# Reordering of the attention heads, the za gate projections and the merge and chunk stages in the layer schedule

A Trainium2 kernel in Tile, reviewed for correctness before it was run.

## The reference

~~~python
import math
import jax, jax.numpy as jnp
from jax import lax
import numpy as np
D_MODEL = 1024
BATCH = 1
SEQ = 256
DEPTH = 2
GDN_HEADS = 8
GDN_DK = 128
GDN_DV = 128
GDN_QK = GDN_HEADS * GDN_DK
GDN_WIDTH = GDN_HEADS * GDN_DV
GDN_CONV_CH = 2 * GDN_QK + GDN_WIDTH
CONV_WIDTH = 5
CHUNK = 64
DIFF_HEADS = 8
DIFF_DH = 64
DIFF_DV = 2 * DIFF_DH
DIFF_QK = DIFF_HEADS * 2 * DIFF_DH
DIFF_WIDTH = DIFF_HEADS * DIFF_DV
Q_BLOCK = 128
ROPE_THETA = 500000.0
ROPE_DIM = DIFF_DH // 4
EPS = 1e-6
_SEG = (GDN_QK, GDN_QK, GDN_WIDTH, 4 * GDN_HEADS, GDN_WIDTH,
        DIFF_QK, DIFF_QK, DIFF_WIDTH, DIFF_WIDTH, D_MODEL, D_MODEL)
N_IN = sum(_SEG)
SPLIT_IDX = tuple(sum(_SEG[:i + 1]) for i in range(len(_SEG) - 1))
kernel_name = "hybrid_gdn_diffattn_gated_merge_encoder"
def rmsnorm(x, w):
    xf = x.astype(jnp.float32)
    y = xf * lax.rsqrt(jnp.mean(xf * xf, axis=-1, keepdims=True) + EPS)
    return y.astype(x.dtype) * w
def l2norm(x):
    return x * lax.rsqrt(jnp.sum(x * x, axis=-1, keepdims=True) + EPS)
def short_conv(x, w):
    pad = CONV_WIDTH // 2
    return lax.conv_general_dilated(
        x, w[:, None, :].astype(x.dtype), window_strides=(1,), padding=[(pad, pad)],
        dimension_numbers=("NWC", "WIO", "NWC"), feature_group_count=x.shape[-1])
def chunk_gated_delta(q, k, v, g, beta):
    f32 = jnp.float32
    q, k, v, g, beta = (t.astype(f32) for t in (q, k, v, g, beta))
    bsz, nh, seq, dk = k.shape
    dv = v.shape[-1]
    nc = seq // CHUNK
    q = q * dk ** -0.5
    kb = k * beta[..., None]
    vb = v * beta[..., None]
    rs = lambda t: t.reshape(bsz, nh, nc, CHUNK, t.shape[-1])
    q, k, kb, vb = rs(q), rs(k), rs(kb), rs(vb)
    g = jnp.cumsum(g.reshape(bsz, nh, nc, CHUNK), axis=-1)
    lower = jnp.tril(jnp.ones((CHUNK, CHUNK), dtype=bool))
    strict = jnp.tril(jnp.ones((CHUNK, CHUNK), dtype=bool), -1)
    gdiff = g[..., :, None] - g[..., None, :]
    decay = jnp.where(lower, jnp.exp(jnp.where(lower, gdiff, 0.0)), 0.0)
    L = jnp.where(strict, jnp.einsum('bhncd,bhnmd->bhncm', kb, k) * decay, 0.0)
    eye = jnp.eye(CHUNK, dtype=f32)
    T = lax.linalg.triangular_solve(eye + L, jnp.broadcast_to(eye, L.shape),
                                    left_side=True, lower=True, unit_diagonal=True)
    u = jnp.einsum('bhncm,bhnme->bhnce', T, vb)
    w = jnp.einsum('bhncm,bhnmd->bhncd', T, kb * jnp.exp(g)[..., None])
    qk = jnp.where(lower, jnp.einsum('bhncd,bhnmd->bhncm', q, k) * decay, 0.0)
    def step(state, inp):
        q_c, k_c, u_c, w_c, g_c, qk_c = inp
        v_new = u_c - jnp.einsum('bhcd,bhde->bhce', w_c, state)
        o = (jnp.einsum('bhcd,bhde->bhce', q_c * jnp.exp(g_c)[..., None], state)
             + jnp.einsum('bhcm,bhme->bhce', qk_c, v_new))
        g_last = g_c[..., -1]
        state = (state * jnp.exp(g_last)[..., None, None]
                 + jnp.einsum('bhcd,bhce->bhde', k_c * jnp.exp(g_last[..., None] - g_c)[..., None], v_new))
        return state, o
    xs = tuple(jnp.moveaxis(t, 2, 0) for t in (q, k, u, w, g, qk))
    state0 = jnp.zeros((bsz, nh, dk, dv), f32)
    _, o = lax.scan(step, state0, xs)
    return jnp.moveaxis(o, 0, 2).reshape(bsz, nh, seq, dv)
def gated_delta_branch(q, k, v, ab, z, conv_w, a_log, dt_bias, norm_w):
    bsz, seq, _ = q.shape
    f32 = jnp.float32
    qkv = jax.nn.silu(short_conv(jnp.concatenate([q, k, v], axis=-1), conv_w))
    q, k, v = jnp.split(qkv, (GDN_QK, 2 * GDN_QK), axis=-1)
    heads = lambda t, d: t.reshape(bsz, seq, GDN_HEADS, d).transpose(0, 2, 1, 3).astype(f32)
    q = l2norm(heads(q, GDN_DK))
    k = l2norm(heads(k, GDN_DK))
    v = heads(v, GDN_DV)
    ab = ab.reshape(bsz, seq, 4, GDN_HEADS).transpose(2, 0, 3, 1).astype(f32)
    beta = jax.nn.sigmoid(ab[:2])
    g = (-jnp.exp(a_log.astype(f32))[:, None, :, None]
         * jax.nn.softplus(ab[2:] + dt_bias.astype(f32)[:, None, :, None]))
    o_fwd = chunk_gated_delta(q, k, v, g[0], beta[0])
    flip = lambda t: jnp.flip(t, axis=2)
    o_bwd = flip(chunk_gated_delta(flip(q), flip(k), flip(v), flip(g[1]), flip(beta[1])))
    o = rmsnorm(o_fwd + o_bwd, norm_w.astype(f32))
    o = o.transpose(0, 2, 1, 3).reshape(bsz, seq, GDN_WIDTH).astype(z.dtype)
    return o * jax.nn.silu(z)
def partial_rope(t, cos, sin):
    half = ROPE_DIM // 2
    c = cos[:, :, None, None, :].astype(t.dtype)
    s = sin[:, :, None, None, :].astype(t.dtype)
    x1 = t[..., :half]
    x2 = t[..., half:ROPE_DIM]
    return jnp.concatenate([x1 * c - x2 * s, x2 * c + x1 * s, t[..., ROPE_DIM:]], axis=-1)
def diff_attention_branch(q, k, v, z, cos, sin, lam_params, subln_w, lambda_init):
    bsz, seq, _ = q.shape
    f32 = jnp.float32
    q = partial_rope(q.reshape(bsz, seq, DIFF_HEADS, 2, DIFF_DH), cos, sin) * (DIFF_DH ** -0.5)
    k = partial_rope(k.reshape(bsz, seq, DIFF_HEADS, 2, DIFF_DH), cos, sin)
    q = q.transpose(3, 0, 2, 1, 4)
    k = k.transpose(3, 0, 2, 1, 4)
    v = v.reshape(bsz, seq, DIFF_HEADS, DIFF_DV).transpose(0, 2, 1, 3)
    lp = lam_params.astype(f32)
    lam = jnp.exp(jnp.sum(lp[0] * lp[1])) - jnp.exp(jnp.sum(lp[2] * lp[3])) + lambda_init
    n_blk = seq // Q_BLOCK
    qb = q.reshape(2, bsz, DIFF_HEADS, n_blk, Q_BLOCK, DIFF_DH).transpose(3, 0, 1, 2, 4, 5)
    def attend(q_blk):
        s = jnp.einsum('nbhqd,nbhkd->nbhqk', q_blk, k).astype(f32)
        p = jax.nn.softmax(s, axis=-1)
        a = p[0] - lam * p[1]
        return jnp.einsum('bhqk,bhkd->bhqd', a.astype(v.dtype), v)
    o = lax.map(attend, qb)
    o = o.transpose(1, 2, 0, 3, 4).reshape(bsz, DIFF_HEADS, seq, DIFF_DV)
    o = rmsnorm(o, subln_w) * (1.0 - lambda_init)
    o = o.transpose(0, 2, 1, 3).reshape(bsz, seq, DIFF_WIDTH)
    return o * jax.nn.silu(z)
def setup_inputs(seed: int = 0) -> dict:
    key = jax.random.key(seed)
    ks = jax.random.split(key, 16)
    f32 = jnp.float32
    x = jax.random.normal(ks[0], (BATCH, SEQ, D_MODEL), f32)
    positions = (jnp.arange(SEQ, dtype=jnp.int32)[None, :]
                 + jax.random.randint(ks[1], (BATCH, 1), 0, 4096, dtype=jnp.int32))
    norm_w = 1.0 + 0.02 * jax.random.normal(ks[2], (DEPTH, D_MODEL), f32)
    w_in = jax.random.normal(ks[3], (DEPTH, D_MODEL, N_IN), f32) * D_MODEL ** -0.5
    conv_w = jax.random.normal(ks[4], (DEPTH, CONV_WIDTH, GDN_CONV_CH), f32) * CONV_WIDTH ** -0.5
    a_log = jnp.log(jax.random.uniform(ks[5], (DEPTH, 2, GDN_HEADS), f32, 1.0, 16.0))
    dt = jnp.exp(jax.random.uniform(ks[6], (DEPTH, 2, GDN_HEADS), f32, math.log(1e-3), math.log(1e-1)))
    dt_bias = dt + jnp.log(-jnp.expm1(-dt))
    gdn_norm_w = 1.0 + 0.02 * jax.random.normal(ks[7], (DEPTH, GDN_DV), f32)
    diff_lambda = 0.1 * jax.random.normal(ks[8], (DEPTH, 4, DIFF_DH), f32)
    diff_subln_w = 1.0 + 0.02 * jax.random.normal(ks[9], (DEPTH, DIFF_DV), f32)
    w_pa = jax.random.normal(ks[10], (DEPTH, GDN_WIDTH, D_MODEL), f32) * GDN_WIDTH ** -0.5
    w_pb = jax.random.normal(ks[11], (DEPTH, DIFF_WIDTH, D_MODEL), f32) * DIFF_WIDTH ** -0.5
    w_out = jax.random.normal(ks[12], (DEPTH, D_MODEL, D_MODEL), f32) * D_MODEL ** -0.5
    final_norm_w = 1.0 + 0.02 * jax.random.normal(ks[13], (D_MODEL,), f32)
    return {"x": x, "positions": positions, "norm_w": norm_w, "w_in": w_in, "conv_w": conv_w,
            "a_log": a_log, "dt_bias": dt_bias, "gdn_norm_w": gdn_norm_w,
            "diff_lambda": diff_lambda, "diff_subln_w": diff_subln_w, "w_pa": w_pa,
            "w_pb": w_pb, "w_out": w_out, "final_norm_w": final_norm_w}
def reference(x, positions, norm_w, w_in, conv_w, a_log, dt_bias, gdn_norm_w,
              diff_lambda, diff_subln_w, w_pa, w_pb, w_out, final_norm_w):
    inv_freq = ROPE_THETA ** (-(jnp.arange(0, ROPE_DIM, 2, dtype=jnp.float32) / ROPE_DIM))
    angles = positions.astype(jnp.float32)[..., None] * inv_freq
    cos, sin = jnp.cos(angles), jnp.sin(angles)
    for l in range(DEPTH):
        h = rmsnorm(x, norm_w[l])
        proj = h @ w_in[l]
        (q_a, k_a, v_a, ab_a, z_a, q_b, k_b, v_b, z_b,
         gate_a, gate_b) = jnp.split(proj, SPLIT_IDX, axis=-1)
        y_a = gated_delta_branch(q_a, k_a, v_a, ab_a, z_a, conv_w[l], a_log[l], dt_bias[l], gdn_norm_w[l])
        lambda_init = 0.8 - 0.6 * math.exp(-0.3 * l)
        y_b = diff_attention_branch(q_b, k_b, v_b, z_b, cos, sin, diff_lambda[l], diff_subln_w[l], lambda_init)
        merged = (jax.nn.sigmoid(gate_a) * (y_a @ w_pa[l])
                  + jax.nn.sigmoid(gate_b) * (y_b @ w_pb[l]))
        x = x + merged @ w_out[l]
    return rmsnorm(x, final_norm_w)
_drawn_inputs = setup_inputs
def setup_inputs(seed=0):
    import zlib
    import numpy as np
    out = dict(_drawn_inputs(seed))
    spreads = {}
    factors = {'norm_w': 2.785,
     'gdn_norm_w': 6.407,
     'diff_lambda': 3.625,
     'diff_subln_w': 8.0,
     'final_norm_w': 2.739}
    for name, (base, spread) in spreads.items():
        noise = np.random.default_rng([zlib.crc32(name.encode()), seed]).standard_normal(out[name].shape)
        drawn = base * np.exp(spread * noise) if base else spread * noise
        out[name] = __import__('jax').numpy.asarray(drawn.astype(out[name].dtype))
    for name, factor in factors.items():
        out[name] = (out[name] * factor).astype(out[name].dtype)
    return out
~~~

## The kernel before

This version passed the check below.

Parts that the change does not touch are left out, as marked.

~~~python
import math
from contextlib import ExitStack, nullcontext
import concourse.bass as bass
import concourse.tile as tile
from concourse import mybir
from concourse._compat import with_exitstack
F32 = mybir.dt.float32
F32R = mybir.dt.float32r
I32 = mybir.dt.int32
AF = mybir.ActivationFunctionType
ALU = mybir.AluOpType
AX = mybir.AxisListType
PSUM = bass.MemoryType.PSUM
DRAM = bass.MemoryType.DRAM
P = 128
DM = 1024
KT = DM // P
SEQ = 256
NM = SEQ // P
DEPTH = 2
NH = 8
TAPS = 5
DH = 64
RD = 8
EPS = 1e-6
HP = None
WARM = 1
BIG = -1.0e30
INV_FREQ = [
# ... lines 30 to 38 left out
TWO_PI_A = 6.28125
TWO_PI_B = 1.93500518798828125e-3
TWO_PI_C = 2.0 * math.pi - TWO_PI_A - TWO_PI_B
C_QA, C_KA, C_VA, C_AB, C_ZA = 0, 1024, 2048, 3072, 3104
C_QB, C_KB, C_VB, C_ZB, C_GA, C_GB = 4128, 5152, 6176, 7200, 8224, 9248
# ... lines 44 to 62 left out
):
    nc = tc.nc
    V, S, G, T = nc.vector, nc.scalar, nc.gpsimd, nc.tensor
    def pool(name, bufs=1, space=None):
        kw = {} if space is None else {"space": space}
        return ctx.enter_context(tc.tile_pool(name=name, bufs=bufs, **kw))
# ... lines 69 to 77 left out
    def bank(name):
        return ps_m.tile([P, 512], F32, tag="m", name=name)
    def banks2(name):
        return [ps_p.tile([P, 512], F32, tag="p", name=f"{name}{i}") for i in range(2)]
    def bank_c(name):
        return ps_c.tile([P, 512], F32, tag="c", name=name)
# ... lines 84 to 88 left out
    ident = const.tile([P, P], F32, name="ident")
    tri = const.tile([P, 2, P], F32, name="tri")
# ... lines 91 to 93 left out
    id2 = const.tile([64, 32], F32, name="id2")
# ... lines 95 to 99 left out
    mhalf = const.tile([P, 16], F32, name="mhalf")
    phalf = const.tile([P, 16], F32, name="phalf")
    G.memset(mhalf, -0.5)
    G.memset(phalf, 0.5)
    pos_i = const.tile([P, NM], I32, name="pos_i")
    with nc.allow_non_contiguous_dma(reason="one position per partition"):
        G.dma_start(out=pos_i, in_=positions.rearrange("o (m p) -> p (o m)", p=P))
    def e4(name, tag):
        return [big.tile([P, NM, 512], F32, tag=tag, name=f"{name}_{i}", bufs=2) for i in range(2)]
    def heads4(ap):
        return ap.rearrange("p (h e) -> p h e", e=P)
    def rsqrt_rows(dst, src, scale, n, power=None):
        pre = small.tile([P, 16], F32, tag="rspre", name="rspre")
        G.tensor_scalar(pre[:, :n], src, scale, EPS, ALU.mult, ALU.add)
        mark["pow"] = G.tensor_tensor(dst, pre[:, :n], (power or mhalf)[:, :n], ALU.pow).ins
    def norm_row(w_row, nm):
        row = work.tile([P, DM], F32, tag="w4c", name=f"wr_{nm}", bufs=3)
# ... lines 117 to 121 left out
    def norm_weights(w_row, nm):
        wb = work.tile([P, DM], F32, tag="w4c", name=f"wb_{nm}", bufs=3)
        nc.sync.dma_start(out=wb, in_=w_row.partition_broadcast(P))
        return [wb[:, :512], wb[:, 512:]]
    def norm_tiles(nm, m):
        return (work.tile([P, DM], F32, tag="w4c", name=f"h_{nm}{m}", bufs=3),
                small.tile([P, 1], F32, tag="xr", name=f"xr_{nm}{m}"),
                small.tile([P, 2], F32, tag="xss", name=f"xss_{nm}{m}"))
# ... lines 130 to 160 left out
    def pair(nm):
        return [big.tile([P, 2, 4, SEQ], F32R, tag="p8", name=f"{nm}_{i}", bufs=4) for i in range(2)]
    def behind(ins):
        return nullcontext() if ins is None else tc.issue_after(ins)
    def weights(w, c0, n, nm, homes=(None,) * 4, ahead=True, later=None, spare=()):
        for kp in range(4):
            act, dve = (later or {}).get(kp, (None, None))
            with tc.high_priority(offset=HP) if ahead and homes[kp] is None else nullcontext():
                if homes[kp] is not None:
                    hi, lo = homes[kp][:, 0], homes[kp][:, 1]
                else:
                    hi = wpool.tile([P, 2, 512], F32R, tag="hi", name=f"hi_{nm}{kp}", bufs=2)
                    lo = wpool.tile([P, 2, 512], F32R, tag="lo", name=f"lo_{nm}{kp}", bufs=2)
                if kp in spare:
                    raw = work.tile([P, 2, 512], F32, tag="w4a", name=f"raw_{nm}{kp}", bufs=2)
                else:
                    raw = wpool.tile([P, 2, 512], F32, tag="raw", name=f"raw_{nm}{kp}", bufs=3)
# ... lines 178 to 199 left out
    def homes(tags, nm):
        for tag, n in tags:
            t_ = big.tile([P, n, 2, 2, 512], F32R, tag=tag, name=f"w{tag}_{nm}")
# ... lines 203 to 251 left out
    U_ = big.tile([P, 2, 16, P], F32, name="U_")
# ... lines 253 to 270 left out
    for l in range(DEPTH):
# ... lines 272 to 293 left out
        if l == 0:
# ... lines 295 to 297 left out
            pos_f = const.tile([P, NM], F32, name="pos_f")
            with tc.issue_after(mark["norm", 1][1]):
                V.tensor_copy(pos_f, pos_i)
            freq = const.tile([P, RD], F32, name="freq")
            for i, f in enumerate(INV_FREQ):
                V.memset(freq[:, i : i + 1], f)
            ang = const.tile([P, NM, RD], F32, name="ang")
            for m in range(NM):
                V.tensor_scalar(ang[:, m, :], freq, pos_f[:, m : m + 1], None, ALU.mult)
            turns = const.tile([P, NM, RD], F32, name="turns")
            turns_i = const.tile([P, NM, RD], I32, name="turns_i")
# ... lines 309 to 313 left out
            PI_IN = 3.1415925
            V.tensor_scalar(ang, ang, PI_IN, -PI_IN, ALU.min, ALU.max)
            sin = const.tile([P, NM, RD], F32, name="sin")
            cos = const.tile([P, NM, RD], F32, name="cos")
            ang2 = const.tile([P, NM, RD], F32, name="ang2")
            over = const.tile([P, NM, RD], F32, name="over")
# ... lines 320 to 323 left out
        cw_rows = work.tile([TAPS * 24, P], F32, tag="cwr", name=f"cwr{l}", bufs=1)
# ... lines 325 to 327 left out
        cw = small.tile([P, TAPS, 24], F32, tag="cw", name=f"cw{l}")
        V.tensor_copy(cw.rearrange("p t b -> p (t b)"), cw_ps[:, : TAPS * 24])
        prm = small.tile([P, 2, 16], F32, tag="prm", name=f"prm{l}")
# ... lines 331 to 336 left out
        nega = small.tile([P, 16], F32, tag="nega", name=f"nega{l}")
        S.activation(nega, prm[:, 0, :], AF.Exp)
        V.tensor_scalar(nega, nega, -1.0, None, ALU.mult)
        nw = small.tile([P, 2], F32, tag="nw", name=f"nw{l}")
# ... lines 341 to 345 left out
        lp = work.tile([P, 4, DH], F32, tag="w2c", name=f"lp{l}", bufs=3)
# ... lines 347 to 349 left out
        lq = work.tile([P, 2, DH], F32, tag="w2c", name=f"lq{l}", bufs=3)
        for i in range(2):
            V.tensor_tensor(lq[:, i, :], lp[:, 2 * i, :], lp[:, 2 * i + 1, :], ALU.mult)
        ls = small.tile([P, 2], F32, tag="ls", name=f"ls{l}")
# ... lines 354 to 359 left out
        neglam = small.tile([P, 1], F32, tag="neglam", name=f"neglam{l}")
        V.scalar_tensor_tensor(neglam, ls[:, 1:2], -lam0, ls[:, 0:1], ALU.add, ALU.subtract)
        sqj = work.tile([P, P], F32, tag="sqj", name=f"sqj{l}", bufs=1)
        qkT = [big.tile([P, 2, 4, SEQ], F32, tag="p8", name=f"qkT{l}_{i}", bufs=4) for i in range(2)]
        def qk_part(s_, i):
                def evac_qk(m, ps):
                    st = work.tile([P, 512], F32, tag="w2a", name=f"stg{l}{s_}{i}{m}", bufs=2)
# ... lines 367 to 370 left out
                    r4 = small.tile([P, 2, 8, 2, RD], F32, tag="r4", name=f"r4{l}{s_}{i}{m}", bufs=1)
# ... lines 372 to 383 left out
        ab = small.tile([P, NM, 32], F32, tag="ab", name=f"ab{l}")
        wab = wpool.tile([P, 2, 512], F32, tag="raw", name=f"wab{l}", bufs=3)
        wab = wab.rearrange("p a b -> p (a b)")[:, : KT * 32].rearrange("p (k c) -> p k c", k=KT)
        nc.sync.dma_start(out=wab, in_=wl[:, C_AB : C_AB + 32].rearrange("(k p) c -> p k c", p=P))
        wabr = wpool.tile([P, 2, 512], F32R, tag="hi", name=f"wabr{l}", bufs=2)
# ... lines 389 to 394 left out
        abp = ps_p.tile([P, 512], F32, tag="p", name=f"abp{l}")
# ... lines 396 to 399 left out
        abT = work.tile([64, SEQ], F32, tag="w2c", name=f"abT{l}", bufs=3)
# ... lines 401 to 406 left out
        a_ = small.tile([P, NM, 32], F32, tag="ga_", name=f"ga_{l}")
        V.tensor_scalar(a_[:, :, 0:16], ab[:, :, 0:16], -1.0, None, ALU.mult)
        V.tensor_tensor(a_[:, :, 16:32], ab[:, :, 16:32], mid(prm[:, 1, :], NM), ALU.add)
        e_ = small.tile([P, NM, 40], F32, tag="ge_", name=f"ge_{l}")
# ... lines 411 to 414 left out
        kq = big.tile([P, NH, NM, 2, P], F32, tag="kq", name=f"kq{l}")
        ktm = big.tile([P, NM, NH, P], F32, tag="ktm", name=f"ktm{l}")
        vtm = big.tile([P, NM, NH, P], F32, tag="vtm", name=f"vtm{l}")
        ssk = small.tile([P, NM, NH], F32, tag="ssk", name=f"ssk{l}")
        ssq = small.tile([P, NM, NH], F32, tag="ssq", name=f"ssq{l}")
        nrm = small.tile([P, NM, NH], F32, tag="nrm", name=f"nrm{l}")
        def conv(seg, c_base, slot, g):
            def evac_conv(acc, b0):
                vf = []
                for b in range(2):
                    j4 = b0 + b
                    cb = c_base // P + 4 * g + j4
                    ca = work.tile([P, SEQ], F32, tag="conv", name=f"cv{seg}{l}{g}{j4}", bufs=2)
# ... lines 428 to 434 left out
                    th = work.tile([P, SEQ], F32, tag="vf", name=f"th{seg}{l}{g}{j4}", bufs=2)
# ... lines 436 to 463 left out
        gdr = dram.tile([NM, 8, 2, P], F32, tag="gdr", name=f"gdr{l}")
        lnc = small.tile([P, 2, NM, NH], F32, tag="lnc", name=f"lnc{l}")
        nE = small.tile([P, 4, NH], F32, tag="nE", name=f"nE{l}")
        E_ = small.tile([P, 4, NH], F32, tag="E_", name=f"E_{l}")
        def log_decays():
            kss = e_[:, :, 32:40]
            V.tensor_scalar(kss, ssk, 4.0 * EPS, None, ALU.add)
            kh = small.tile([P, NM, NH], F32, tag="kh", name=f"kh{l}")
# ... lines 472 to 479 left out
            glog = small.tile([P, NM, 16], F32, tag="glog", name=f"glog{l}")
# ... lines 481 to 487 left out
            grow = work.tile([8, 4, P], F32, tag="w2c", name=f"grow{l}", bufs=3)
# ... lines 489 to 495 left out
            ngc = small.tile([P, 4, NH], F32, tag="ngc", name=f"ngc{l}")
# ... lines 497 to 501 left out
        A = big.tile([P, 2, NM, 4, P], F32, tag="A", name=f"A{l}")
        B = big.tile([P, NM, NH, 2, P], F32, tag="B", name=f"B{l}")
        kds = small.tile([P, 2, NH], F32, tag="kds", name=f"kds{l}")
# ... lines 505 to 526 left out
        def weigh_k(g, c):
            dec = B[:, c, 4 * g : 4 * g + 4].rearrange("p h d i -> p d h i")
            dsum = work.tile([P, 4, P], F32, tag="w2c", name=f"dsum{l}{g}{c}", bufs=3)
# ... lines 530 to 535 left out
        adr = dram.tile([4, 16, 32, 32], F32, tag="adr", name=f"adr{l}")
        udr = dram.tile([2, 4, 2, 16, 32, 32], F32, tag="udr", name=f"udr{l}")
        la, lt, X = (work.tile([P, 32, 32], F32, tag="w4c", name=f"{nm}{l}", bufs=3) for nm in ("la", "lt", "X"))
        tmp = work.tile([P, 256], F32, tag="fstmp", name=f"fstmp{l}", bufs=1)
# ... lines 540 to 572 left out
        def merges(g):
            U = U_[:, g]
            T64 = work.tile([P, 16, 64], F32, tag="w4c", name=f"T64{l}{g}", bufs=3)
            G.memset(T64[blk(0), 0:8, 32:64], 0.0)
            G.memset(T64[blk(3), 8:16, 0:32], 0.0)
            for b in range(4):
                co = 32 * (b % 2)
                G.dma_start(out=T64[blk(b), :, co : co + 32],
                            in_=udr[1, b, g].rearrange("t j i -> j t i"))
            yield
            for b in range(4 if g == 0 else 0):
                G.dma_start(out=U_[blk(b), :, :, blk(b)].rearrange("j g t i -> j (g t) i"),
                            in_=udr[0, b].rearrange("g t j i -> j (g t) i"))
            yield
            v4 = lambda ap: ap.rearrange("p (c h i) -> p c h i", c=NM, h=4)
            y64p = v4(bank_c(f"y64p{l}{g}")[:, :256])
            y64 = work.tile([P, NM, 4, 32], F32, tag="w2c", name=f"y64{l}{g}", bufs=3)
            order = [(c, j4, mm, d) for c, j4 in every for mm in range(2) for d in range(2)]
            order.sort(key=lambda k: k != (0, 0, 1, 1))
            first = mark["proj"] if g == 0 else None
            for n_, (c, j4, mm, d) in enumerate(order):
                b0, b1 = srcdst(d, mm)
                co = 32 * (b0 % 2)
                with behind(first):
                    mm_ = T.matmul(y64p[blk(b1), c, j4, :], A[blk(b0), g, c, j4, blk(b1)],
                                   T64[blk(b0), tix(d, c, j4), co : co + 32], start=True, stop=True)
                if n_ == 0:
                    first = mm_.ins
            S.copy(y64, y64p)
            yield
            zt64 = v4(bank_c(f"zt64{l}{g}")[:, :256])
            z64 = v4(bank_c(f"z64{l}{g}")[:, :256])
            for c, j4 in every:
                for mm in range(2):
                    for d in range(2):
                        b0, b1 = srcdst(d, mm)
                        T.matmul(zt64[blk(b0), c, j4, :], y64[blk(b1), c, j4, :],
                                 U[blk(b1), tix(d, c, j4), blk(b1)], start=True, stop=True)
            for c, j4 in every:
                for d in range(2):
                    b0, b1 = srcdst(d, d)
                    T.matmul(z64[blk(b1), c, j4, :], U[blk(b1), tix(d, c, j4), blk(b1)],
                             y64[blk(b1), c, j4, :], start=True, stop=True)
            for d in range(2):
                td = slice(8 * d, 8 * d + 8)
                fl = lambda z, b: z[blk(b)].rearrange("p c h i -> p (c h) i")
                for mm in range(2):
                    b0, b1 = srcdst(d, mm)
                    S.mul(U[blk(b0), td, blk(b1)], fl(zt64, b0), -1.0)
                b0, b1 = srcdst(d, d)
                co = 32 * (b0 % 2)
                S.mul(T64[blk(b1), td, co : co + 32], fl(z64, b1), -1.0)
            yield
            y128p = v4(bank_c(f"y128p{l}{g}"))
            y128 = work.tile([P, NM, 4, 64], F32, tag="w2c", name=f"y128{l}{g}", bufs=3)
            for c, j4 in every:
                for d in range(2):
                    ha, hb = halves[d], halves[1 - d]
                    T.matmul(y128p[hb, c, j4, :], A[ha, g, c, j4, hb], T64[ha, tix(d, c, j4), :],
                             start=True, stop=True)
            S.copy(y128, y128p)
            yield
            zt128 = v4(bank_c(f"zt128{l}{g}"))
            for c, j4 in every:
                for d in range(2):
                    ha, hb = halves[d], halves[1 - d]
                    T.matmul(zt128[ha, c, j4, :], y128[hb, c, j4, :], U[hb, tix(d, c, j4), hb],
                             start=True, stop=True)
            for d in range(2):
                ha, hb = halves[d], halves[1 - d]
                S.mul(U[ha, 8 * d : 8 * d + 8, hb], zt128[ha].rearrange("p c h i -> p (c h) i"), -1.0)
            yield
        def chunks(g):
            U = U_[:, g]
            h0 = 4 * g
            hs4 = slice(h0, h0 + 4)
            def four(nm, lhs, rhs):
                ps = bank_c(f"{nm}{l}{g}")
                for j4 in range(4):
                    T.matmul(ps[:, j4 * P : (j4 + 1) * P], lhs(j4), rhs(j4), start=True, stop=True)
                return ps
            y1 = [A[:, g, d] for d in range(2)]
            st = [ktm[:, d, hs4, :] for d in range(2)]
            y2 = [vtm[:, 1 - d, hs4, :] for d in range(2)]
            for d in range(2):
                ps = four(f"y1p{d}", lambda j: U[:, tix(d, d, j), :], lambda j: vtm[:, d, h0 + j, :])
                S.copy(flat(y1[d]), ps)
            yield
            for d in range(2):
                G.tensor_tensor(st[d], st[d], last(kds[:, d, hs4], P), ALU.mult)
                ps = four(f"sp{d}", lambda j: st[d][:, j, :], lambda j: y1[d][:, j, :])
                S.copy(flat(st[d]), ps)
            yield
            for d in range(2):
                cs = 1 - d
                ps = four(f"ks{d}", lambda j: kq[:, h0 + j, cs, 0, :], lambda j: st[d][:, j, :])
                for j4 in range(4):
                    V.scalar_tensor_tensor(y2[d][:, j4, :], ps[:, j4 * P : (j4 + 1) * P],
                                           nE[:, 2 * d + cs, h0 + j4 : h0 + j4 + 1],
                                           y2[d][:, j4, :], ALU.mult, ALU.add)
            yield
            for d in range(2):
                cs = 1 - d
                ps = four(f"y2p{d}", lambda j: U[:, tix(d, cs, j), :], lambda j: y2[d][:, j, :])
                S.copy(flat(y2[d]), ps)
                ps = four(f"qs{d}", lambda j: kq[:, h0 + j, cs, 1, :], lambda j: st[d][:, j, :])
                for j4 in range(4):
                    S.activation(osb(g, cs)[:, j4, :], ps[:, j4 * P : (j4 + 1) * P], AF.Copy,
                                 scale=E_[:, 2 * d + cs, h0 + j4 : h0 + j4 + 1])
            yield
            for c in range(NM):
                po = bank_c(f"po{l}{g}{c}")
                for j4 in range(4):
                    for d in range(2):
                        yy = y1[d] if d == c else y2[d]
                        T.matmul(po[:, j4 * P : (j4 + 1) * P], B[:, c, h0 + j4, d, :], yy[:, j4, :],
                                 start=d == 0, stop=d == 1)
                V.tensor_tensor(osb(g, c), heads4(po), osb(g, c), ALU.add)
            yield
        s_all = small.tile([P, NH, 2, NM], F32, tag="s_all", name=f"s_all{l}")
        ssb = small.tile([P, NM, NH], F32, tag="ssb", name=f"ssb{l}")
        ob = e4(f"ob{l}", "eo")
        def head(h):
            es = work.tile([P, 2, NM, SEQ], F32, tag="w4a", name=f"es{l}{h}", bufs=2)
            mx = small.tile([P, 2, NM], F32, tag="mx", name=f"mx{l}{h}")
            sp = banks2(f"sc{l}{h}")
            for qt in range(NM):
                for n in (1, 0):
                    rows = slice(64 * n, 64 * n + 64)
                    with nullcontext() if n else tc.high_priority(offset=HP):
                        mm = T.matmul(sp[n][:, qt * SEQ : (qt + 1) * SEQ],
                                      qkT[h // 4][rows, 0, h % 4, qt * P : (qt + 1) * P],
                                      qkT[h // 4][rows, 1, h % 4, :], start=True, stop=True)
                    if qt or not n:
                        tc.keep_in_program_order(mm)
            for n in range(2):
                spv = sp[n].rearrange("p (q k) -> p q k", q=NM)
                V.tensor_reduce(mx[:, n, :], spv, AX.X, ALU.max, negate=True)
                for qt in range(NM):
                    S.activation(es[:, n, qt, :], spv[:, qt, :], AF.Exp, bias=mx[:, n, qt : qt + 1],
                                 accum_out=s_all[:, h, n, qt : qt + 1])
            cc = small.tile([P, NM], F32, tag="cc", name=f"cc{l}{h}")
            V.reciprocal(cc, s_all[:, h, 1, :])
            V.scalar_tensor_tensor(cc, s_all[:, h, 0, :], neglam, cc, ALU.mult, ALU.mult)
            ap_ = bank(f"at{l}{h}")
            aT = work.tile([P, NM, SEQ], F32, tag="w2a", name=f"aT{l}{h}", bufs=2)
            for qt in range(NM):
                V.scalar_tensor_tensor(es[:, 0, qt, :], es[:, 1, qt, :], cc[:, qt : qt + 1],
                                       es[:, 0, qt, :], ALU.mult, ALU.add)
                for kt in range(NM):
                    T.transpose(ap_[:, kt * SEQ + qt * P : kt * SEQ + (qt + 1) * P],
                                es[:, 0, qt, kt * P : (kt + 1) * P], ident)
            S.copy(aT.rearrange("p k q -> p (k q)"), ap_)
            op_ = bank(f"av{l}{h}")
            for qt in range(NM):
                for kt in range(NM):
                    T.matmul(op_[:, qt * P : (qt + 1) * P], aT[:, kt, qt * P : (qt + 1) * P],
                             vb[h // 4][:, kt, h % 4 * P : h % 4 * P + P], start=kt == 0, stop=kt == NM - 1)
            oh = ob[h // 4][:, :, h % 4 * P : h % 4 * P + P]
            S.copy(oh, op_[:, :SEQ].rearrange("p (q e) -> p q e", q=NM))
            for qt in range(NM):
                S.activation(sqj[:, :P], oh[:, qt, :], AF.Square, accum_out=ssb[:, qt, h : h + 1])
        zb = e4(f"zb{l}", "ex")
        za = [work.tile([P, NM, 512], F32, tag="w4c", name=f"za{l}_{i}", bufs=3) for i in range(2)]
        def z_part(z, c_base, nm, i):
            def evac_z(m, ps):
                silu2(z[i][:, m, :], ps)
            proj_tm(hT, wl, c_base + 512 * i, 512, evac_z, f"{nm}{l}{i}")
        conv("k", C_KA, 0, 0)
        conv("k", C_KA, 0, 1)
        vb_part(1)
        log_decays()
        conv("q", C_QA, 1, 0)
        qk_part(0, 0)
        decays(0, 0)
        weigh_k(0, 0)
        decays(0, 1)
        weigh_k(0, 1)
        decays(1, 0)
        weigh_k(1, 0)
        decays(1, 1)
        weigh_k(1, 1)
        turn_blocks()
        weigh_q(0, 0)
        weigh_q(0, 1)
        conv("q", C_QA, 1, 1)
        take_blocks()
        qk_part(0, 1)
        weigh_q(1, 0)
        weigh_q(1, 1)
        substitute(0, 31)
        spread_blocks()
        conv("v", C_VA, None, 0)
        qk_part(1, 0)
        conv("v", C_VA, None, 1)
        qk_part(1, 1)
        head(0)
        z_part(zb, C_ZB, "zb", 0)
        head(1)
        z_part(zb, C_ZB, "zb", 1)
        head(2)
        head(3)
        z_part(za, C_ZA, "za", 0)
        in_step(merges(0), merges(1))
        head(4)
        head(5)
        in_step(chunks(0), chunks(1))
        z_part(za, C_ZA, "za", 1)
        head(6)
        head(7)
        r0 = small.tile([P, NM, NH], F32, tag="r0", name=f"r0{l}")
        V.reciprocal(r0, s_all[:, :, 0, :].rearrange("p h q -> p q h"))
        rb = small.tile([P, NM, NH], F32, tag="rb", name=f"rb{l}")
        V.tensor_tensor(ssb, ssb, r0, ALU.mult)
        V.tensor_tensor(ssb, ssb, r0, ALU.mult)
        rsqrt_rows(rb.rearrange("p q h -> p (q h)"), ssb.rearrange("p q h -> p (q h)"), 1.0 / P, 16)
        V.scalar_tensor_tensor(rb, rb, 0.5 * (1.0 - lam0), r0, ALU.mult, ALU.mult)
        def gated(o_, z_, r_, nw_, yT, nm):
            for i in range(2):
                for m in range(NM):
                    zv, ov = heads4(z_[i][:, m, :]), o_(i, m)
                    for j in range(4):
                        V.scalar_tensor_tensor(ov[:, j, :], ov[:, j, :],
                                               r_[:, m, 4 * i + j : 4 * i + j + 1],
                                               zv[:, j, :], ALU.mult, ALU.mult)
                    split_T(yT[i], ov, m, f"{nm}{i}", w=nw_)
        ybT = pair(f"ybT{l}")
        gated(lambda i, m: heads4(ob[i][:, m, :]), zb, rb, nw[:, 1:2], ybT, f"yb{l}")
        def gate(c_base, nm, tag):
            gt = e4(nm, tag)
            for i in range(2):
                def evac_g(m, ps, i=i):
                    S.activation(gt[i][:, m, :], ps, AF.Tanh, scale=0.5)
                proj_tm(hT, wl, c_base + 512 * i, 512, evac_g, f"{nm}{i}")
            return gt
        def branch(yT, w_, gt, nm):
            for i in range(2):
                def evac_p(m, ps, i=i):
                    gs = gt[i][:, m, :]
                    V.scalar_tensor_tensor(gs, gs, 1.0, ps, ALU.add, ALU.mult)
                proj_tm(yT, w_, 512 * i, 512, evac_p, f"{nm}{i}")
        gtb = gate(C_GB, f"gb{l}", "ev")
        branch(ybT, w_pb[l], gtb, f"pb{l}")
        gta = gate(C_GA, f"ga{l}", "eo")
        rq2 = small.tile([P, NM, NH], F32, tag="rq2", name=f"rq2{l}")
        rq = small.tile([P, NM, NH], F32, tag="rq", name=f"rq{l}")
        V.tensor_scalar(rq2, ssq, 0.25 * P, EPS * P, ALU.mult, ALU.add)
        G.tensor_tensor(rq.rearrange("p c h -> p (c h)"), rq2.rearrange("p c h -> p (c h)"),
                        mhalf, ALU.pow)
        V.tensor_tensor(rq2, rq, rq, ALU.mult)
        sso = small.tile([P, NM, NH], F32, tag="sso", name=f"sso{l}")
        for m in range(NM):
            for h in range(NH):
                S.activation(sqj[:, :P], osb(h // 4, m)[:, h % 4, :], AF.Square,
                             accum_out=sso[:, m, h : h + 1])
        V.tensor_tensor(sso, sso, rq2, ALU.mult)
        ro = small.tile([P, NM, NH], F32, tag="ro", name=f"ro{l}")
        rsqrt_rows(ro.rearrange("p c h -> p (c h)"), sso.rearrange("p c h -> p (c h)"), 1.0 / P, 16)
        V.scalar_tensor_tensor(ro, ro, 0.5, rq, ALU.mult, ALU.mult)
        yaT = big.tile([P, 2, 2, 4, SEQ], F32R, tag="B", name=f"yaT{l}")
        yaT = [yaT[:, i] for i in range(2)]
        gated(osb, za, ro, nw[:, 0:1], yaT, f"ya{l}")
        branch(yaT, w_pa[l], gta, f"pa{l}")
        mT = pair(f"mT{l}")
        for i in range(2):
            for m in range(NM):
                V.tensor_tensor(gta[i][:, m, :], gta[i][:, m, :], gtb[i][:, m, :], ALU.add)
                split_T(mT[i], heads4(gta[i][:, m, :]), m, f"mg{l}{i}")
        xt = e4(f"xt{l + 1}", "ex")
        for i in range(2):
            nc.sync.dma_start(out=xt[i], in_=xdr[:, i])
        def evac_o(i):
            def evac(m, ps):
                xs = xt[i][:, m, :]
                mark["evac_o", i, m] = V.scalar_tensor_tensor(xs, ps, 0.5, xs, ALU.mult, ALU.add).ins
            return evac
        proj_tm(mT, w_out[l], 0, 512, evac_o(0), f"o{l}0",
                [None, None] + list(homes((("ktm", 1), ("vtm", 1)), f"o{l}0")))
        more = l + 1 < DEPTH
        wb = norm_weights(norm_w[l + 1] if more else final_norm_w, f"n{l + 1}")
        o_last = proj_by_tile(mT, w_out[l], 512, evac_o(1), f"o{l}1",
                              list(homes((("kq", 2), ("B", 2)), f"o{l}1")), spare=(1, 3),
                              turn=lambda m: mark["turn", 0, 0] if m and more else None)
        outs = []
        for m in range(NM if not more else 0):
            outs.append(norm_tiles("nf", m))
            h, r, ss = outs[m]
            S.activation(h[:, 512:], xt[0][:, m, :], AF.Square, accum_out=ss[:, 0:1])
            V.tensor_tensor(h[:, :512], xt[0][:, m, :], wb[0], ALU.mult)
        if more:
            hT = pair(f"hT{l + 1}")
            xdr = dram.tile([P, 2, NM, 512], F32, tag="xdr", name=f"xdr{l}")
        for m, _ in enumerate(o_last):
            if more:
                prenorm(m, xt, wb, l + 1)
            else:
                h, r, ss = outs[m]
                hv = h.rearrange("p (i d) -> p i d", i=2)
                norm_factor(xt, m, h, r, ss, (1,))
                S.activation(hv[:, 0], hv[:, 0], AF.Copy, scale=r)
                V.scalar_tensor_tensor(hv[:, 1], xt[1][:, m, :], r, wb[1], ALU.mult, ALU.mult)
                for i in range(2):
                    nc.sync.dma_start(out=out[0, m * P : (m + 1) * P, 512 * i : 512 * i + 512],
                                      in_=hv[:, i])
        if more:
            for i in range(2):
                with behind(mark["pow"] if i else None):
                    G.dma_start(out=xdr[:, i], in_=xt[i])
_INS = ["x", "positions", "norm_w", "w_in", "conv_w", "a_log", "dt_bias", "gdn_norm_w",
        "diff_lambda", "diff_subln_w", "w_pa", "w_pb", "w_out", "final_norm_w"]
def kernel(**inputs):
    import numpy as _np
    import concourse.bacc as _bacc
    from concourse.bass_utils import run_bass_kernel_spmd as _run
    nc = _bacc.Bacc("TRN2", target_bir_lowering=False, num_devices=1)
    arrays, args = {}, []
    for name in _INS:
        a = _np.ascontiguousarray(inputs[name])
        arrays[f"in_{name}_dram"] = a
        args.append(nc.dram_tensor(f"in_{name}_dram", a.shape, mybir.dt.from_np(a.dtype),
                                   kind="ExternalInput").ap())
    args.append(nc.dram_tensor("out_0_dram", (1, SEQ, DM), F32, kind="ExternalOutput").ap())
    with tile.TileContext(nc, schedule_with_timeline_sim=True) as tc:
        hybrid_encoder(tc, *args)
    r = _run(nc, [arrays], core_ids=[0])
    return r.results[0]["out_0_dram"]
~~~

## The change

The change spreads work that keeps the engines busy around the two latency-bound stages of the gated-delta branch. The second half of the `za` projection moves up between `head(4)` and `head(5)`, both ahead of the merges. `head(6)` then separates the merges from the chunks, and `head(7)` follows the chunks. No arithmetic changes; only the order in which independent pieces are emitted does.

~~~diff
--- before.py
+++ after.py
@@ -772,14 +772,14 @@
         z_part(zb, C_ZB, "zb", 1)
         head(2)
         head(3)
         z_part(za, C_ZA, "za", 0)
+        head(4)
+        z_part(za, C_ZA, "za", 1)
+        head(5)
         in_step(merges(0), merges(1))
-        head(4)
-        head(5)
+        head(6)
         in_step(chunks(0), chunks(1))
-        z_part(za, C_ZA, "za", 1)
-        head(6)
         head(7)
         r0 = small.tile([P, NM, NH], F32, tag="r0", name=f"r0{l}")
         V.reciprocal(r0, s_all[:, :, 0, :].rearrange("p h q -> p q h"))
         rb = small.tile([P, NM, NH], F32, tag="rb", name=f"rb{l}")
~~~

## The check

The check is the build for the chip, then a run in the instruction-level simulator with its race detector on. The run must end, and the outputs must be finite and agree with the reference within bounds. The ways it can end:

A. it passes
B. a data race: two accesses to the same memory (SBUF, PSUM or DRAM) that nothing orders, a PSUM bank conflict among them
C. a semaphore race: a wait that different increments can meet, or an increment or clear that is not ordered with a wait and can change what the wait sees
D. deadlock or hang: instructions wait on each other for ever, whether the build finds the cycle, the simulator stops, or the run times out
E. NaN or inf turns up in an output or on the way
F. wrong values: finite, but they differ from the reference by more than the check allows
G. a read of memory that was never written or still holds another tile's data, or an access out of bounds
H. the build refuses the kernel: no space, an operand or instruction that the hardware rules do not allow, or a check of the builder such as low-precision accumulation
I. the chip stops the program with an error

## The review, before the run

The diff only moves calls. Operands, shapes, dtypes and instruction bodies stay the same, so the risk lies in tile lifetimes and in the order in which tiles of one tag receive slots.

**SBUF tag `w4c`, three slots (the place that deserves the least trust).** Its users in this stretch are:
- `la, lt, X`, each 32·32·4 = 4 KiB per partition;
- `za[0]` and `za[1]`, each 2·512·4 = 4 KiB;
- `T64` for g = 0 and g = 1, each 16·64·4 = 4 KiB.

All are declared with `bufs=3`. The solve tiles are finished with after `substitute` and `spread_blocks`, so three slots come free.

Before the change the first writes went `za[0]`, `T64(0)`, `T64(1)`, which is exactly three. `za[1]` was first written after the chunks, when both `T64` tiles were dead.

After the change the order is `za[0]`, `za[1]`, `T64(0)`, `T64(1)`. Both `za` tiles stay live until `gated(osb, za, ro, nw[:, 0:1], yaT, f"ya{l}")`. That call reads `osb`, which the chunks produce, and the chunks need `U` from the merges. Neither `za` slot can therefore come back during the merges. `T64(0)` takes the third slot, and `T64(1)` must wait for `T64(0)` to be released.

**Can `T64(0)` be released first?** Its last readers are the `y128p` matmuls, `T.matmul(y128p[hb, c, j4, :], A[ha, g, c, j4, hb], T64[ha, tix(d, c, j4), :],`. The question is whether merges(0) can run that far without merges(1).

The body of `in_step` is not shown. Its name, and the matching `yield`s (including the empty loop `range(4 if g == 0 else 0)` for g = 1), indicate that the two generators advance alternately. The first writes in the PSUM tag `c` then go `y64p(0)`, `y64p(1)`, `zt64(0)`, `z64(0)`, `zt64(1)`, `z64(1)`, `y128p(0)`, `y128p(1)`.

Tiles of one tag are first written in code order, which gives this chain:
1. `G.memset(T64[blk(0), 0:8, 32:64], 0.0)` for g = 1 waits for the slot of `T64(0)`.
2. That slot waits for the `y128p(0)` matmuls.
3. `y128p(0)` and `zt64(0)` stand behind `y64p(1)` in tag `c`.
4. `y64p(1)` is written by matmuls that read `T64(1)`, whose first write is step 1.

The chain closes on itself. Extra `c` banks would not help, since the block is order and not count. Other ready work such as `head(6)` can be pulled forward, but it frees no `w4c` slot. The cycle would close in layer 0, while the kernel is built.

Possible escapes are an `in_step` that runs merges(0) to its end first, or out-of-order first writes within a tag.

**Other areas checked:**
- PSUM tags `p` and `m`: `head` and `z_part` take and release their banks within their own bodies, so the new order adds no long-lived holder.
- `z_part(za, C_ZA, "za", 1)` reads `hT`, which `gate` still needs later, so the earlier read is safe.
- `mark["proj"]`: if it is set by each projection, it now names a `za[1]` matmul. That matmul is earlier in program order, so `behind(first)` adds no backward edge.
- `head(4)` to `head(7)` use `qkT`, `vb`, `ob`, `s_all` and `ssb`, all written before this stretch or by column per head. None of them depends on the merges.
- `ssb` and `s_all` are complete before `V.reciprocal(r0, ...)`, because `head(7)` still precedes it.
- Races: Tile derives the ordering from accesses and no manual semaphore is touched.
- Uninitialised reads: the memsets and DMAs that fill `T64` are unchanged.
- Numerics: the same operations run on the same values.
- Space: no tile is added and no `bufs` is changed, so the SBUF and PSUM footprint is the same.

Chances: A 7%, B 1%, C 1%, D 86%, E 0.5%, F 1%, G 1.5%, H 1.5%, I 0.5%.

Forecast: D

## The result

The version deadlocked.

~~~text
DeadlockException: Deadlock detected!
Tile T6401_2636 (needed by I-2637, InstMemset from kernel.py::576) is waiting for a slot of tag 'w4c' of pool 'work' (bufs=3); all of that tag's slots are held by T6400_2629, za0_0_361, za0_1_362.
Tile raw_vb101_4152 (needed by I-4153, InstDMACopy from kernel.py::178) is waiting for a slot of tag 'w4a' of pool 'work' (bufs=2); all of that tag's slots are held by raw_o011_4026, raw_o013_4034.
Tile wkq_o01_4015 (needed by I-4028, InstTensorCopy from kernel.py::182) is waiting for a slot of tag 'kq' of pool 'big' (bufs=1); all of that tag's slots are held by kq0_336.
Tile hi_pa002_3787 (needed by I-3791, InstTensorCopy from kernel.py::182) is waiting for a slot of tag 'hi' of pool 'wpool' (bufs=2); all of that tag's slots are held by hi_pa000_3751, hi_pa001_3769.
Tile raw_pa011_3847 (needed by I-3848, InstDMACopy from kernel.py::178) is waiting for a slot of tag 'raw' of pool 'wpool' (bufs=3); all of that tag's slots are held by raw_pa002_3789, raw_pa003_3807, raw_pa010_3829.
If the tiles on a line above must be live at the same time, raise bufs= for their tag or give some of them another tag.
  line 895, in kernel: with tile.TileContext(nc, schedule_with_timeline_sim=True) as tc:
~~~

## The repair

A later version passed the same check. Against the failing version:

~~~diff
--- before.py
+++ after.py
@@ -768,24 +768,24 @@
         qk_part(1, 1)
         head(0)
         z_part(zb, C_ZB, "zb", 0)
         head(1)
         z_part(zb, C_ZB, "zb", 1)
         head(2)
         head(3)
         z_part(za, C_ZA, "za", 0)
         head(4)
-        z_part(za, C_ZA, "za", 1)
         head(5)
         in_step(merges(0), merges(1))
+        z_part(za, C_ZA, "za", 1)
         head(6)
+        head(7)
         in_step(chunks(0), chunks(1))
-        head(7)
         r0 = small.tile([P, NM, NH], F32, tag="r0", name=f"r0{l}")
         V.reciprocal(r0, s_all[:, :, 0, :].rearrange("p h q -> p q h"))
         rb = small.tile([P, NM, NH], F32, tag="rb", name=f"rb{l}")
         V.tensor_tensor(ssb, ssb, r0, ALU.mult)
         V.tensor_tensor(ssb, ssb, r0, ALU.mult)
         rsqrt_rows(rb.rearrange("p q h -> p (q h)"), ssb.rearrange("p q h -> p (q h)"), 1.0 / P, 16)
         V.scalar_tensor_tensor(rb, rb, 0.5 * (1.0 - lam0), r0, ALU.mult, ALU.mult)
         def gated(o_, z_, r_, nw_, yT, nm):
             for i in range(2):
~~~

## Why

The fault is the position of `z_part(za, C_ZA, "za", 1)`, which the change moved above `in_step(merges(0), merges(1))`. The tag `w4c` has three slots. Its users here are the two `za` tiles and the two `T64` tiles.

Both `za` tiles come from one list comprehension placed ahead of the schedule. A tile takes its slot at its first write, however, and that write is in `z_part`. Moving the call therefore moves the moment at which `za[1]` starts to hold a slot.

**Code order after the change**
1. `z_part(za, C_ZA, "za", 0)` first writes `za0_0_361`.
2. `z_part(za, C_ZA, "za", 1)` first writes `za0_1_362`.
3. The first step of `merges(0)` first writes `T6400_2629`, which takes the third slot.
4. The first step of `merges(1)` first writes `T6401_2636` with a memset. That is the waiter, I-2637.

All three holders precede the waiter. The tool's first line names exactly these: `all of that tag's slots are held by T6400_2629, za0_0_361, za0_1_362`.

None of the three can be released:
- The `za` tiles are read by `gated(osb, za, ro, nw[:, 0:1], yaT, f"ya{l}")`. That call needs the chunks' output, and the chunks need `U` from both merges.
- `T6400_2629` is read until the `y128p` matmuls of g = 0.

With the two generators stepping in turn, those matmuls come after the `y64p` matmuls of g = 1 in code order. PSUM tag `c` is first written in that order, and the g = 1 `y64p` matmuls read `T6401_2636`. Waiter and holder thus wait on each other. Before the change the order was `za[0]`, `T64`, `T64`, which fits three slots; `za[1]` came after the chunks, when both `T64` tiles were dead.

The other four lines of the message fit as consequences. `kq0_336` is read by the chunks, so `wkq_o01_4015` cannot have its slot. `raw_o011_4026` and `raw_o013_4034` wait for homes in `kq` and `B`, which the chunks also read. The `pa` weights wait for a projection of `yaT`, which needs the chunks.

**The repair.** The line that cures the fault is the move of `z_part(za, C_ZA, "za", 1)` below `in_step(merges(0), merges(1))`. First writes are then `za[0]`, `T64(0)`, `T64(1)`, `za[1]`. At most three tiles are needed at once, and `za[1]` takes a slot that a finished `T64` gives up. No `bufs` changes; the order of first writes alone takes the cycle away.

Moving `head(7)` above the chunks has nothing to do with it, because `head` takes no `w4c` tile. That `head(4)` and `head(5)` now stand together is only what is left after the projection between them was taken out. No run separates these lines.

**Not settled.** The body of `in_step` and the number of `c` banks are left out, and the message does not say why `T6400_2629` is never released. The chain through tag `c` is the reading the code supports. Raising `bufs` of `w4c` to 4, as the tool hints, is not run.

## On a chip

Nothing reached the chip: the build stopped while assigning slots, so no program existed to hang. On the code shown, the cycle lies in Tile's slot and order rules, and nothing shown says what a hand-built program with this order would do.

## The review in hindsight

The review was right and its letter matched. The deciding step was to list the `w4c` first writes as `za[0]`, `za[1]`, `T64(0)`, `T64(1)` against `bufs=3`, and then to ask whether any of the first three could be freed before the fourth. It did not stop at finding four tiles for three slots, which alone would only have been a delay. It followed the `za` tiles to the `gated(osb, za, ...)` call, and `T64(0)` to the `y128p` matmuls behind `y64p(1)`.

The tool's first line named the same waiter and the same three holders. The review named an `in_step` that runs merges(0) to its end as one of two escapes, since that body is left out, and gave the evidence for alternation, its name and the matching `yield`s. The tool text does not confirm the chain through tag `c` itself, but neither does it contradict it. No real flaw shows.

## What to carry to other kernels

When calls are reordered in a Tile kernel, list again the first writes of every tag they touch, because a slot is taken at the first write and not at the `tile()` call. For each tile that is written earlier than before, find its last reader. If that reader depends on work that still needs a slot of the same tag, that slot is lost to this work, and the slots that remain must be enough for it. Where two generators run in step, count the tiles that both hold across a `yield` as live together.
